# A change to a kernel

A Trainium2 kernel in Tile for eight cores. Each change is traced through the code before it is run; then its result is given, and at the end why.

## The inputs

From the reference program:

~~~python
D_MODEL = 1024
BATCH = 1
SEQ = 256
DEPTH = 1
RNN_WIDTH = 512
RNN_BLOCKS = 8
RNN_BLOCK = RNN_WIDTH // RNN_BLOCKS
RNN_CONV = 4
RG_C = 8.0
NSA_HEADS = 8
NSA_KV_HEADS = 2
HEAD_DIM = 64
NSA_GROUP = NSA_HEADS // NSA_KV_HEADS
NSA_WIDTH = NSA_HEADS * HEAD_DIM
KV_WIDTH = NSA_KV_HEADS * HEAD_DIM
N_NSA_BRANCHES = 3
CMP_LEN = 32
CMP_STRIDE = 16
CMP_HIDDEN = 128
SEL_LEN = 64
SEL_TOPK = 16
WINDOW = 512
Q_BLOCK = 128
SC_WIDTH = 512
SC_CONV = 3
N_MIXERS = 3
N_GROUPS = 4
EXPERTS_PER_GROUP = 8
N_EXPERTS = N_GROUPS * EXPERTS_PER_GROUP
EXPERT_HIDDEN = 256
TOPK_IN_GROUP = 2
IN_SPLITS = (RNN_WIDTH, RNN_WIDTH, NSA_WIDTH) + (KV_WIDTH,) * 6 + (NSA_HEADS * N_NSA_BRANCHES,) + (SC_WIDTH,) * 3 + (N_MIXERS * D_MODEL,)
IN_WIDTH = sum(IN_SPLITS)
RMS_EPS = 1e-6
NEG_INF = -1e30
FORCE_SCORE = 1e6
kernel_name = 'hybrid_rglru_nsa_shortconv_hmoe'
~~~

The reference program's inputs, by name, type and shape, before any split over the cores:

~~~text
x: bfloat16 [1, 256, 1024]
mix_norm: bfloat16 [1, 1024]
w_in: bfloat16 [1, 1024, 6936]
rnn_conv_w: bfloat16 [1, 4, 512]
rnn_conv_b: bfloat16 [1, 512]
rg_wa: bfloat16 [1, 8, 64, 64]
rg_ba: bfloat16 [1, 8, 64]
rg_wx: bfloat16 [1, 8, 64, 64]
rg_bx: bfloat16 [1, 8, 64]
rg_lambda: bfloat16 [1, 512]
cmp_pe: bfloat16 [1, 2, 32, 64]
cmp_w1: bfloat16 [1, 2, 2048, 128]
cmp_b1: bfloat16 [1, 2, 128]
cmp_w2: bfloat16 [1, 2, 128, 64]
cmp_b2: bfloat16 [1, 2, 64]
q_norm: bfloat16 [1, 64]
k_norm: bfloat16 [1, 3, 64]
sc_conv_w: bfloat16 [1, 3, 512]
w_rnn_out: bfloat16 [1, 512, 1024]
w_nsa_out: bfloat16 [1, 512, 1024]
w_sc_out: bfloat16 [1, 512, 1024]
w_out: bfloat16 [1, 1024, 1024]
ffn_norm: bfloat16 [1, 1024]
router_group_w: bfloat16 [1, 1024, 4]
router_group_b: bfloat16 [1, 4]
router_expert_w: bfloat16 [1, 1024, 32]
router_expert_b: bfloat16 [1, 32]
exp_w_gate: bfloat16 [1, 32, 1024, 256]
exp_w_up: bfloat16 [1, 32, 1024, 256]
exp_w_down: bfloat16 [1, 32, 256, 1024]
~~~

## The kernel

This version passes the check below. Lines that stand in the diff are not repeated here, as marked.

~~~python
from concourse import mybir, bass
from concourse.masks import make_identity
F = mybir.dt.float32
B = mybir.dt.bfloat16
ACT = mybir.ActivationFunctionType
ALU = mybir.AluOpType
AX = mybir.AxisListType
SH = ("core_a", "core_b", "hbm")
GROUP = [list(range(8))]
EPS = 1e-6
def input_shard_spec():
    return {
        "rnn_conv_w": (None, None, SH), "rnn_conv_b": (None, SH),
        "rg_wa": (None, SH, None, None), "rg_ba": (None, SH, None),
        "rg_wx": (None, SH, None, None), "rg_bx": (None, SH, None),
        "rg_lambda": (None, SH), "sc_conv_w": (None, None, SH),
        "w_rnn_out": (None, None, SH), "w_nsa_out": (None, None, SH),
        "w_sc_out": (None, None, SH), "w_out": (None, None, SH),
        "ffn_norm": (None, SH), "router_group_w": (None, SH, None),
        "router_expert_w": (None, SH, None),
        "exp_w_gate": (None, SH, None, None), "exp_w_up": (None, SH, None, None),
        "exp_w_down": (None, SH, None, None),
    }
def kernel(tc, ins, outs):
    nc = tc.nc
    V, S, G, T = nc.vector, nc.scalar, nc.gpsimd, nc.tensor
    out = outs[0]
    w_in = ins["w_in"][0]
    pid = nc.sync.partition_id()
# ... lines 30 to 39 stand in the diff
        V.tensor_copy(idf[:], idb[:])
        onef = tile([128, 128], F, "onef")
        V.memset(onef[:], 1.0)
        oneb = tile([128, 128], B, "oneb")
        V.memset(oneb[:], 1.0)
        blk = tile([128, 128], F, "blk")
        V.memset(blk[:], 0.0)
        V.memset(blk[0:64, 0:64], 1.0)
        V.memset(blk[64:128, 64:128], 1.0)
        mneg = tile([128, 128], B, "mneg")
        V.memset(mneg[:], 0.0)
        G.affine_select(out=mneg[:], in_=mneg[:], compare_op=ALU.is_ge, fill=-1e30, base=0, pattern=[[-1, 128]], channel_multiplier=1)
        ups = tile([128, 128], B, "ups")
        V.memset(ups[:], 1.0)
        G.affine_select(out=ups[:], in_=ups[:], compare_op=ALU.is_gt, fill=0.0, base=0, pattern=[[1, 128]], channel_multiplier=-1)
        mc = tile([128, 2, 15], F, "mc")
        V.memset(mc[:], 0.0)
        G.affine_select(out=mc[:], in_=mc[:], compare_op=ALU.is_ge, fill=-1e30, base=-31, pattern=[[128, 2], [-16, 15]], channel_multiplier=1)
        anym = tile([128, 2], F, "anym")
        V.memset(anym[:], 1.0)
        G.affine_select(out=anym[:], in_=anym[:], compare_op=ALU.is_ge, fill=0.0, base=-31, pattern=[[128, 2]], channel_multiplier=1)
        ioti = tile([128, 256], mybir.dt.int32, "ioti")
        G.iota(ioti[:], pattern=[[1, 256]], base=0, channel_multiplier=0)
        iot = tile([128, 256], F, "iot")
# ... lines 64 to 73 stand in the diff
            for dst, off, n in specs:
# ... lines 75 to 88 stand in the diff
        nc.sync.dma_start(out=wo[0:64], in_=ins["w_rnn_out"][0].rearrange("(r p) c -> p r c", p=64))
        nc.sync.dma_start(out=wo[64:128], in_=ins["w_sc_out"][0].rearrange("(r p) c -> p r c", p=64))
        nc.sync.dma_start(out=won[:], in_=ins["w_nsa_out"][0].rearrange("(r p) c -> p r c", p=64))
        wout = tile([128, 8, 128], B, "wout")
# ... lines 93 to 98 stand in the diff
        for e in range(4):
# ... lines 100 to 144 stand in the diff
        dg = tile([128, 2, 128], F, "dg")
        rbp = ps("rbp")
        for a in range(2):
            V.tensor_scalar(dg[:, a], idf[:], rst[:, a:a + 1], None, ALU.mult)
            T.matmul(rbp[:, 128 * a:128 * a + 128], lhsT=onef[:], rhs=dg[:, a], start=True, stop=True)
        rbc = tile([128, 256], F, "rbc")
        V.tensor_copy(rbc[:], rbp[:, 0:256])
        gcf = tile([128, 8], F, "gcf")
        V.tensor_copy(gcf[:], gcol[:])
        xhi = tile([128, 8, 256], B, "xhi")
# ... lines 155 to 168 stand in the diff
        T.transpose(prp[:, 0:79], PR[0:79, :], idb[0:79, 0:79])
        PT = tile([128, 79], F, "PT")
        V.tensor_copy(PT[:], prp[:, 0:79])
        def pc(i, lo=0, hi=128):
            return PT[lo:hi, i:i + 1]
        lam = tile([64, 4], F, "lam")
        hb = tile([64, 2], F, "hb")
        V.tensor_scalar(hb[:], PT[0:64, 69:71], 0.5, None, ALU.mult)
        V.tensor_scalar(lam[:, 0:1], pc(71, 0, 64), -1.0, None, ALU.mult)
        V.tensor_tensor(lam[:, 1:2], lam[:, 0:1], pc(71, 0, 64), ALU.min)
        S.activation(lam[:, 1:2], lam[:, 1:2], ACT.Exp)
        S.activation(lam[:, 1:2], lam[:, 1:2], ACT.Ln, bias=1.0)
        V.scalar_tensor_tensor(lam[:, 2:3], lam[:, 0:1], 0.0, lam[:, 1:2], ALU.max, ALU.add)
        V.tensor_scalar(lam[:, 2:3], lam[:, 2:3], 4.0, None, ALU.mult)
        V.tensor_scalar(lam[:, 3:4], lam[:, 2:3], -1.0, None, ALU.mult)
        def proj(name, cols, lo=False, dst=None, rows=slice(0, 128)):
            p = ps(name) if dst is None else dst
            n = 16 if lo else 8
            for k in range(8):
                T.matmul(p[rows, 0:256], lhsT=cols(k), rhs=xhi[:, k], start=k == 0, stop=k == n - 1)
            if lo:
# ... lines 190 to 203 stand in the diff
            S.activation(sq[:], p[:, 0:256], ACT.Square)
            sp = ps("ss" + nm)
            T.matmul(sp[:, 0:256], lhsT=blk[:], rhs=sq[:], start=True, stop=True)
            rs = tile([128, 256], F, "rs" + nm)
# ... lines 208 to 228 stand in the diff
        rysh = tile([128, 256], F, "rysh")
        S.copy(rysh[:], p6[:, 0:256])
        ci = tile([128, 259], F, "ci")
        V.memset(ci[:, 0:3], 0.0)
        S.copy(ci[0:64, 3:259], p5[0:64, 0:256])
        V.tensor_tensor(ci[64:128, 3:259], p5[64:128, 0:256], rysh[64:128, :], ALU.mult)
        p7 = ps("p7")
        for k in range(8):
            T.matmul(p7[64:128, 0:256], lhsT=w_rs[:, k, 256:320], rhs=xhi[:, k], start=k == 0, stop=k == 7)
        cv = tile([128, 256], F, "cv")
        V.tensor_scalar(cv[:], ci[:, 0:256], pc(64), pc(68), ALU.mult, ALU.add)
        for i in range(1, 4):
            V.scalar_tensor_tensor(cv[:], ci[:, i:i + 256], pc(64 + i), cv[:], ALU.mult, ALU.add)
        V.tensor_tensor(RS[64:128, :], p7[64:128, 0:256], cv[64:128, :], ALU.mult)
        ub = tile([64, 256], B, "ub")
        V.tensor_copy(ub[:], cv[0:64, :])
# ... lines 245 to 250 stand in the diff
            p = ps(f"pcm{j}")
            for l in range(16):
                T.matmul(p[:, 0:17], lhsT=cw1[:, j, l], rhs=kc2[j][:, 2 * l:2 * l + 257:16], start=l == 0, stop=l == 15)
            V.tensor_tensor(bt[:, j:j + 1], p[:, 16:17], pc(77 + j), ALU.add)
            z = tile([128, 15], F, f"cz{j}")
            V.tensor_scalar(z[:], p[:, 0:15], bt[:, j:j + 1], None, ALU.add)
            z2 = tile([128, 15], F, f"cz2{j}")
            V.tensor_tensor(z2[:], z[:], z[:], ALU.mult)
            V.tensor_scalar(z2[:], z2[:], 0.044715, 1.0, ALU.mult, ALU.add)
            V.tensor_tensor(z2[:], z2[:], z[:], ALU.mult)
            S.activation(z2[:], z2[:], ACT.Exp, scale=-2 * 0.7978845608028654)
            V.tensor_scalar(z2[:], z2[:], 1.0, None, ALU.add)
            V.reciprocal(z2[:], z2[:])
            V.tensor_tensor(hid[:, j, 0:15], z2[:], z[:], ALU.mult)
        pk = ps("pk")
        T.matmul(pk[0:64, 0:15], lhsT=cw2[:, 0], rhs=hid[:, 0, 0:15], start=True, stop=True)
        kcp = tile([64, 15], F, "kcp")
        V.tensor_scalar(kcp[:], pk[0:64, 0:15], pc(75, 0, 64), None, ALU.add)
        ksq = tile([64, 15], F, "ksq")
        V.tensor_tensor(ksq[:], kcp[:], kcp[:], ALU.mult)
        pk2 = ps("pk2")
        T.matmul(pk2[0:64, 0:15], lhsT=blk[0:64, 0:64], rhs=ksq[:], start=True, stop=True)
        krs = tile([64, 15], F, "krs")
        S.activation(krs[:], pk2[0:64, 0:15], ACT.Ln, scale=1.0 / 64, bias=epst[0:64])
        S.activation(krs[:], krs[:], ACT.Exp, scale=-0.5)
        kcn = tile([64, 15], F, "kcn")
        V.scalar_tensor_tensor(kcn[:], kcp[:], pc(74, 0, 64), krs[:], ALU.mult, ALU.mult)
        pvc = ps("pvc")
        T.matmul(pvc[0:15, 0:64], lhsT=hid[:, 1, 0:15], rhs=cw2[:, 1], start=True, stop=False)
        T.matmul(pvc[0:15, 0:64], lhsT=oneb[0:1, 0:15], rhs=b2r[:], start=False, stop=True)
        vc = tile([15, 64], B, "vc")
        V.tensor_copy(vc[:], pvc[0:15, 0:64])
        mx = tile([128, 2, 3], F, "mx")
        nm = tile([128, 2, 3], F, "nm")
# ... lines 285 to 295 stand in the diff
        scm = tile([128, 2, 15], F, "scm")
        for a in range(2):
            T.matmul(sp[:, 16 * a:16 * a + 15], lhsT=qn[0:64, 128 * a:128 * a + 128], rhs=kcn[:], start=True, stop=True)
        V.tensor_tensor(scm[:], sp[:, 0:32].rearrange("p (a c) -> p a c", a=2)[:, :, 0:15], mc[:], ALU.add)
        V.reduce_max(mx[:, :, 0], scm[:], axis=AX.X)
        V.tensor_scalar(nm[:, :, 1:3], mx[:, :, 1:3], -0.125, None, ALU.mult)
        V.tensor_scalar(nm[:, :, 0:1], mx[:, :, 0:1], -0.125, None, ALU.mult)
        for a in range(2):
            sc[0, a] = scm[:, a]
        P = {}
        fac = tile([128, 2, 3], F, "fac")
        for j in (1, 2, 0):
            for a in range(2):
                n = 15 if j == 0 else 128 * (a + 1)
                P[j, a] = tile([128, n], B, f"P{j}{a}")
                S.activation(P[j, a][:], sc[j, a], ACT.Exp, scale=0.125, bias=nm[:, a, j:j + 1], accum_out=sm[:, a, j:j + 1])
            V.scalar_tensor_tensor(fac[:, :, j], ge[:, :, j], 1.0, sm[:, :, j], ALU.add, ALU.mult)
            V.reciprocal(fac[:, :, j], fac[:, :, j])
            if j == 0:
                V.tensor_tensor(fac[:, :, 0], fac[:, :, 0], anym[:], ALU.mult)
# ... lines 316 to 327 stand in the diff
            T.transpose(pct[0:15, 128 * a:128 * a + 128], P[0, a][:], idb[:])
        V.tensor_copy(PTc[:], pct[0:15, 0:256])
        yp = ps("yp")
        for a in range(2):
            o = yp[0:64, 128 * a:128 * a + 128]
            mine = [(i, j, kb) for i, (j, aa, kb) in enumerate(blocks) if aa == a]
            for n, (i, j, kb) in enumerate(mine):
                T.matmul(o, lhsT=vt[:, kb, 64 * (j - 1):64 * j], rhs=PTs[:, i], start=n == 0, stop=False)
# ... lines 336 to 369 stand in the diff
            i0 = cc.remote_dma_broadcast_einops(RSa[:], RS[:], remote_sem=cc.sems[0], repeat="R p f -> S p R f")
            i1 = cc.remote_dma_broadcast_einops(YNa[:], YN[:], remote_sem=cc.sems[1], repeat="R p f -> S p R f")
            cc.wait_inc(cc.sems[0], i0, acquire=[RSa[:]])
            cc.wait_inc(cc.sems[1], i1, acquire=[YNa[:]])
        acc = tile([128, 256], F, "acc")
        tmp = [tile([128, 256], F, f"tmp{j}") for j in range(2)]
        mg = tile([128, 256], B, "mg")
        pj = [ps("pj0"), ps("pj2"), ps("pj1")]
        for r in range(8):
            T.matmul(pj[0][:, 0:256], lhsT=wo[0:64, r], rhs=RSa[0:64, r], start=r == 0, stop=r == 7)
            T.matmul(pj[1][:, 0:256], lhsT=wo[64:128, r], rhs=RSa[64:128, r], start=r == 0, stop=r == 7)
        for r in range(8):
            T.matmul(pj[2][:, 0:256], lhsT=won[:, r], rhs=YNa[:, r], start=r == 0, stop=r == 7)
        V.scalar_tensor_tensor(acc[:], tg[:, 0], 1.0, pj[0][:, 0:256], ALU.add, ALU.mult)
        V.scalar_tensor_tensor(tmp[0][:], tg[:, 2], 1.0, pj[1][:, 0:256], ALU.add, ALU.mult)
        G.tensor_tensor(acc[:], acc[:], tmp[0][:], ALU.add)
        V.scalar_tensor_tensor(tmp[1][:], tg[:, 1], 1.0, pj[2][:, 0:256], ALU.add, ALU.mult)
        V.tensor_tensor(mg[:], acc[:], tmp[1][:], ALU.add)
        Ma = tile([128, 8, 256], B, "Ma")
        with tc.collective(replica_groups=GROUP, shared_outs=[Ma[:]], sems=1) as cc:
            i0 = cc.remote_dma_broadcast_einops(Ma[:], mg[:], remote_sem=cc.sems[0], repeat="R p f -> S p R f")
            cc.wait_inc(cc.sems[0], i0, acquire=[Ma[:]])
        x2 = tile([128, 2, 128], F, "x2")
        pay = tile([128, 2, 101], F, "pay")
        payb = pay[:].bitcast(B)
        s37 = tile([128, 2, 37], F, "s37")
        fgf = tile([128, 1], F, "fgf")
        V.tensor_copy(fgf[:], fg[:])
        wrf = tile([128, 36], F, "wrf")
        V.tensor_scalar(wrf[:], wr[:], fgf[:], None, ALU.mult)
        px = ps("px")
        for a in range(2):
            o = px[:, 128 * a:128 * a + 128]
            for r in range(8):
                T.matmul(o, lhsT=Ma[:, r, 128 * a:128 * a + 128], rhs=wout[:, r], start=r == 0, stop=r == 7)
            V.scalar_tensor_tensor(x2[:, a], o, 0.5, xown[:, a], ALU.mult, ALU.add)
            S.activation(junk[:, 0:128], x2[:, a], ACT.Square, accum_out=s37[:, a, 36:37])
            V.tensor_tensor(payb[:, a, 0:128], x2[:, a], fgb[:], ALU.mult)
        x2T = tile([128, 256], F, "x2T")
        pxt = ps("pxt")
        plg = ps("plg")
        for a in range(2):
            T.transpose(pxt[:, 128 * a:128 * a + 128], x2[:, a], idf[:])
        V.tensor_copy(x2T[:], pxt[:, 0:256])
        for a in range(2):
            T.matmul(plg[:, 64 * a:64 * a + 36], lhsT=x2T[:, 128 * a:128 * a + 128], rhs=wrf[:], start=True, stop=True)
        V.tensor_copy(s37[:, :, 0:36], plg[:, 0:128].rearrange("p (a c) -> p a c", a=2)[:, :, 0:36])
        V.tensor_copy(pay[:, :, 64:101], s37[:])
        pa_ = tile([128, 8, 202], F, "pa_")
        with tc.collective(replica_groups=GROUP, shared_outs=[pa_[:]], sems=1) as cc:
# ... lines 420 to 426 stand in the diff
        S.activation(rs2[:], lg[:, :, 36], ACT.Ln, scale=1.0 / 1024, bias=epst[:])
        S.activation(rs2[:], rs2[:], ACT.Exp, scale=-0.5)
        rbf = tile([128, 36], F, "rbf")
        V.tensor_copy(rbf[:], rb[:])
        for a in range(2):
            V.scalar_tensor_tensor(lg[:, a, 0:36], lg[:, a, 0:36], rs2[:, a:a + 1], rbf[:], ALU.mult, ALU.add)
        gmx = tile([128, 2], F, "gmx")
        V.reduce_max(gmx[:], lg[:, :, 0:4], axis=AX.X)
        og = tile([128, 2, 9], F, "og")
        gv = pidv // 2
        V.tensor_copy(og[:, :, 0:8], lg[:, :, bass.ds(gv * 8 + 4, 8)])
        V.tensor_copy(og[:, :, 8:9], lg[:, :, bass.ds(gv, 1)])
        own = tile([128, 2, 4], F, "own")
        V.tensor_copy(own[:], lg[:, :, bass.ds(pidv * 4 + 4, 4)])
        msk = tile([128, 2], F, "msk")
        V.tensor_tensor(msk[:], og[:, :, 8], gmx[:], ALU.is_ge)
        mskb = tile([128, 2], B, "mskb")
        V.tensor_copy(mskb[:], msk[:])
        gx = tile([128, 2, 4], F, "gx")
        V.tensor_tensor(gx[:], lg[:, :, 0:4], gmx[:].unsqueeze(2).to_broadcast([128, 2, 4]), ALU.subtract)
        S.activation(gx[:], gx[:], ACT.Exp)
        gsum = tile([128, 2], F, "gsum")
        V.reduce_sum(gsum[:], gx[:], axis=AX.X)
        t8 = tile([128, 2, 8], F, "t8")
        for a in range(2):
            V.max(t8[:, a], og[:, a, 0:8])
        ex = tile([128, 2, 5], F, "ex")
        V.tensor_tensor(ex[:, :, 0:4], own[:], t8[:, :, 0:1].to_broadcast([128, 2, 4]), ALU.subtract)
        V.tensor_tensor(ex[:, :, 4:5], t8[:, :, 1:2], t8[:, :, 0:1], ALU.subtract)
        V.tensor_scalar(ex[:], ex[:], 0.0, None, ALU.min)
        S.activation(ex[:], ex[:], ACT.Exp)
        den = tile([128, 2], F, "den")
        V.scalar_tensor_tensor(den[:], ex[:, :, 4], 1.0, gsum[:], ALU.add, ALU.mult)
        V.reciprocal(den[:], den[:])
        cb = tile([128, 2, 4], F, "cb")
        V.tensor_tensor(cb[:], own[:], t8[:, :, 1:2].to_broadcast([128, 2, 4]), ALU.is_ge)
        V.tensor_tensor(cb[:], cb[:], ex[:, :, 0:4], ALU.mult)
        cbb = tile([128, 2, 4], B, "cbb")
        V.tensor_tensor(cbb[:], cb[:], den[:].unsqueeze(2).to_broadcast([128, 2, 4]), ALU.mult)
        pps = ps("pps")
        T.matmul(pps[:, 0:2], lhsT=ups[:], rhs=mskb[:], start=True, stop=False, skip_group_check=True)
        T.matmul(pps[:, 1:2], lhsT=oneb[:], rhs=mskb[:, 0:1], start=False, stop=True, skip_group_check=True)
        pos = tile([128, 2], F, "pos")
        V.tensor_copy(pos[:], pps[:, 0:2])
        T.matmul(pps[:, 2:3], lhsT=oneb[:], rhs=mskb[:, 0:1], start=True, stop=False, skip_group_check=True)
        T.matmul(pps[:, 2:3], lhsT=oneb[:], rhs=mskb[:, 1:2], start=False, stop=True, skip_group_check=True)
        cnti = tile([128, 1], mybir.dt.int32, "cnti")
        V.tensor_copy(cnti[:], pps[:, 2:3])
        sel = tile([128, 2, 2, 128], B, "sel")
        xn = tile([128, 2, 8, 128], B, "xn")
        for a in range(2):
# ... lines 478 to 484 stand in the diff
            selT = tile([128, 2, 128], B, f"selT{h}")
            cbs = tile([128, 4, 128], B, f"cbs{h}")
            for kk in range(2):
                p = ps(f"pg{h}{kk}")
                for k in range(4):
                    for a in range(2):
                        T.matmul(p[:, 128 * k:128 * k + 128], lhsT=xn[:, a, 4 * kk + k], rhs=sel[:, h, a], start=a == 0, stop=a == 1)
                (V.tensor_copy if kk == 0 else S.copy)(xs[:, 4 * kk:4 * kk + 4].rearrange("p a b -> p (a b)"), p[:])
            p = ps(f"pst{h}", B)
            for a in range(2):
                T.transpose(p[:, 128 * a:128 * a + 128], sel[:, h, a], idb[:])
            V.tensor_copy(selT[:].rearrange("p a b -> p (a b)"), p[:, 0:256])
            p = ps(f"pcb{h}")
            for e in range(4):
                for a in range(2):
                    T.matmul(p[:, 128 * e:128 * e + 128], lhsT=cbb[:, a, e:e + 1].to_broadcast([128, 128]), rhs=sel[:, h, a], start=a == 0, stop=a == 1)
            V.tensor_copy(cbs[:].rearrange("p a b -> p (a b)"), p[:])
            pd = [ps(f"pd{h}0"), ps(f"pd{h}1")]
            for e in range(4):
                pgu = ps(f"pgu{h}{e}")
                for i, w in enumerate((wg, wu)):
                    for f in range(2):
                        o = pgu[:, 256 * i + 128 * f:256 * i + 128 * f + 128]
                        for k in range(8):
                            T.matmul(o, lhsT=w[e][:, k, 128 * f:128 * f + 128], rhs=xs[:, k], start=k == 0, stop=k == 7)
                sl = tile([128, 256], B, f"sl{h}{e}")
                S.activation(sl[:], pgu[:, 0:256], ACT.Silu)
                hd = tile([128, 2, 128], B, f"hd{h}{e}")
                V.tensor_tensor(hd[:].rearrange("p a b -> p (a b)"), sl[:], pgu[:, 256:512], ALU.mult)
                V.tensor_tensor(hd[:], hd[:], cbs[:, e].unsqueeze(1).to_broadcast([128, 2, 128]), ALU.mult)
                for f in range(2):
                    for c in range(2):
                        T.matmul(pd[c][:], lhsT=hd[:, f], rhs=wd[e][:, f, 512 * c:512 * c + 512], start=e == 0 and f == 0, stop=e == 3 and f == 1)
            ys = tile([128, 1024], B, f"ys{h}")
            V.tensor_copy(ys[:, 0:512], pd[0][:])
            S.copy(ys[:, 512:1024], pd[1][:])
            for a in range(2):
                for c in range(2):
                    p = ps(f"psc{h}{a}{c}")
                    T.matmul(p[:], lhsT=selT[:, a], rhs=ys[:, 512 * c:512 * c + 512], start=True, stop=True)
                    o = gt[:, 4 * c:4 * c + 4, a]
                    pv = p[:].rearrange("p (s f) -> p s f", s=4)
                    if h == 0:
                        (V.tensor_copy if c == 0 else S.copy)(o, pv)
# ... lines 529 to 534 stand in the diff
        yr = tile([128, 256], B, "yr")
        with tc.collective(replica_groups=GROUP, shared_outs=[yr[:]], shared_ins=[gt[:]], sems=1) as cc:
            i0 = cc.remote_dma_broadcast_einops(yr[:], gt[:].rearrange("p s a f -> p s (a f)"), remote_sem=cc.sems[0], reduce="R p S f -> S p f", op=ALU.add)
            cc.wait_inc(cc.sems[0], i0, acquire=[yr[:]], acquire_for_writing=[gt[:]])
        yo = tile([128, 2, 128], B, "yo")
        V.tensor_tensor(yo[:], yr[:].rearrange("p (a f) -> p a f", a=2), x2[:], ALU.add)
        ya = tile([128, 2, 8, 128], B, "ya")
        with tc.collective(replica_groups=GROUP, shared_outs=[ya[:]], sems=1) as cc:
            i0 = cc.remote_dma_broadcast_einops(ya[:], yo[:], remote_sem=cc.sems[0], repeat="R p a f -> S p a R f")
            cc.wait_inc(cc.sems[0], i0, acquire=[ya[:]])
        nc.sync.dma_start(out=out[0].rearrange("(a p) d -> p a d", p=128), in_=ya[:].rearrange("p a r f -> p a (r f)"))
~~~

## The check

Each version is built for the chip and then run in the instruction-level simulator with its race detector on. The run must end, and the outputs must be finite and agree with the reference within bounds. A version can fail by a data race, a semaphore race, a deadlock, NaN or inf, wrong values, a read of memory that it has not written, or a refusal by the build. The simulator fills memory that was never written with NaN and refuses most reads of bytes that still belong to an earlier tile. Tile gives a tile its slot at its first write; tiles of one tag take their slots in the order in which the code first writes them, while other ready work may be reordered; a deadlock over slots is found when the kernel is built.

## Change 1, to the kernel above

~~~diff
--- before.py
+++ after.py
@@ -30,10 +30,16 @@
     pidv = nc.vector.partition_id()
     grp = pid // 4
     with tc.sbuf_pool(name="sb", bufs=1) as sb, tc.psum_pool(name="ps", bufs=8) as pp:
+        act_order = tc.manual_schedule(engines={mybir.EngineType.Activation})
+        act_order.__enter__()
         def tile(shape, dt, name):
             return sb.tile(shape, dt, name=name)
         def ps(name, dt=F):
             return pp.tile([128, 512 if dt == F else 1024], dt, name=name, tag="bank", uniquify=True)
+        LNEXP, TANH, SQRT, SILU = "natural_log_exp_and_others", "exp_and_others", "sqrt_and_others", "silu_and_others"
+        S.preload_act_table_set(LNEXP)
+        PR = tile([80, 128], B, "PR")
+        V.memset(PR[:], 0.0)
         idb = tile([128, 128], B, "idb")
         make_identity(nc, idb[:])
         idf = tile([128, 128], F, "idf")
@@ -64,10 +70,24 @@
         V.tensor_copy(iot[:], ioti[:])
         epst = tile([128, 1], F, "epst")
         V.memset(epst[:], EPS)
-        S.preload_act_table_set("natural_log_exp_and_others")
         x_t = tile([128, 2, 1024], B, "x_t")
         for a in range(2):
-            (nc.sync if a == 0 else nc.scalar).dma_start(out=x_t[:, a], in_=ins["x"][0, 128 * a:128 * a + 128])
+            nc.sync.dma_start(out=x_t[:, a], in_=ins["x"][0, 128 * a:128 * a + 128])
+        gcol = tile([128, 8], B, "gcol")
+        G.dma_start(out=gcol[:], in_=ins["mix_norm"][0].rearrange("(p k) -> p k", p=128))
+        G.dma_start(out=PR[72:73, :].rearrange("r (b d) -> r b d", b=2), in_=ins["q_norm"][:, :].unsqueeze(1).to_broadcast([1, 2, 64]))
+        G.dma_start(out=PR[73:74, :], in_=ins["k_norm"][0, 1:3].rearrange("(o a) d -> o (a d)", o=1))
+        G.dma_start(out=PR[64:68, 0:64], in_=ins["rnn_conv_w"][0])
+        G.dma_start(out=PR[65:68, 64:128], in_=ins["sc_conv_w"][0])
+        G.dma_start(out=PR[68:69, 0:64], in_=ins["rnn_conv_b"][:, :])
+        wab = tile([64, 2, 64], B, "wab")
+        S.dma_start(out=PR[69:70, 0:64], in_=ins["rg_ba"][0])
+        S.dma_start(out=PR[70:71, 0:64], in_=ins["rg_bx"][0])
+        S.dma_start(out=PR[71:72, 0:64], in_=ins["rg_lambda"][:, :])
+        S.dma_start(out=PR[0:64, :].rearrange("r (b d) -> r b d", b=2), in_=ins["cmp_pe"][0].rearrange("a l d -> (a l) d").unsqueeze(1).to_broadcast([64, 2, 64]))
+        S.dma_start(out=PR[74:75, 0:64], in_=ins["k_norm"][0, 0:1])
+        S.dma_start(out=PR[75:77, 0:64], in_=ins["cmp_b2"][0])
+        S.dma_start(out=PR[77:79, :], in_=ins["cmp_b1"][0])
         wk = w_in.rearrange("(p k) c -> p k c", p=128)
         def load_cols(name, specs, tot):
             t = tile([128, 8, tot], B, name)
@@ -75,14 +95,20 @@
                 nc.sync.dma_start(out=t[:, :, dst:dst + n], in_=wk[:, :, bass.ds(off, n)])
             return t
         w_qk = load_cols("w_qk", [(0, pid * 64 + 1024, 64), (64, grp * 64 + 1792, 64), (128, grp * 64 + 2048, 64)], 192)
-        w_cv = load_cols("w_cv", [(0, grp * 64 + 1536, 64), (64, grp * 64 + 1664, 64)], 128)
-        w_v = load_cols("w_v", [(0, grp * 64 + 1920, 64), (64, grp * 64 + 2176, 64), (128, pid * 3 + 2304, 3)], 131)
         w_rs = load_cols("w_rs", [(0, pid * 64, 64), (64, pid * 64 + 2840, 64),
                                   (128, pid * 64 + 512, 64), (192, pid * 64 + 3352, 64),
                                   (256, pid * 64 + 2328, 64)], 320)
+        w_cv = load_cols("w_cv", [(0, grp * 64 + 1536, 64), (64, grp * 64 + 1664, 64)], 128)
+        w_v = load_cols("w_v", [(0, grp * 64 + 1920, 64), (64, grp * 64 + 2176, 64), (128, pid * 3 + 2304, 3)], 131)
+        nc.sync.dma_start(out=wab[:, 0], in_=ins["rg_wa"][0, 0])
+        nc.sync.dma_start(out=wab[:, 1], in_=ins["rg_wx"][0, 0])
         cw1 = tile([128, 2, 16, 128], B, "cw1")
         for j in range(2):
             nc.sync.dma_start(out=cw1[:, j], in_=ins["cmp_w1"][0, j].rearrange("(l p) f -> p l f", p=128))
+        cw2 = tile([128, 2, 64], B, "cw2")
+        nc.sync.dma_start(out=cw2[:], in_=ins["cmp_w2"][0].rearrange("a f d -> f a d"))
+        b2r = tile([1, 64], B, "b2r")
+        nc.sync.dma_start(out=b2r[:], in_=ins["cmp_b2"][0, 1:2])
         w_mg = load_cols("w_mg", [(128 * j, pid * 128 + 3864 + 1024 * j, 128) for j in range(3)], 384)
         wo = tile([128, 8, 128], B, "wo")
         won = tile([64, 8, 128], B, "won")
@@ -93,6 +119,16 @@
         nc.sync.dma_start(out=wout[:], in_=ins["w_out"][0].rearrange("(r p) c -> p r c", p=128))
         xown = tile([128, 2, 128], B, "xown")
         nc.sync.dma_start(out=xown[:], in_=ins["x"][0].rearrange("(a p) d -> p a d", p=128)[:, :, bass.ds(pid * 128, 128)])
+        fg = tile([128, 1], B, "fg")
+        nc.sync.dma_start(out=fg[:], in_=ins["ffn_norm"][0].rearrange("(p k) -> p k", p=128))
+        fgb = tile([128, 128], B, "fgb")
+        nc.sync.dma_start(out=fgb[:], in_=ins["ffn_norm"][0].partition_broadcast(128))
+        wr = tile([128, 36], B, "wr")
+        nc.sync.dma_start(out=wr[:, 0:4], in_=ins["router_group_w"][0])
+        nc.sync.dma_start(out=wr[:, 4:36], in_=ins["router_expert_w"][0])
+        rb = tile([128, 36], B, "rb")
+        nc.sync.dma_start(out=rb[:, 0:4], in_=ins["router_group_b"][0].partition_broadcast(128))
+        nc.sync.dma_start(out=rb[:, 4:36], in_=ins["router_expert_b"][0].partition_broadcast(128))
         wg = [tile([128, 8, 256], B, f"wg{e}") for e in range(4)]
         wu = [tile([128, 8, 256], B, f"wu{e}") for e in range(4)]
         wd = [tile([128, 2, 1024], B, f"wd{e}") for e in range(4)]
@@ -100,45 +136,11 @@
             nc.sync.dma_start(out=wg[e][:], in_=ins["exp_w_gate"][0, e].rearrange("(k p) c -> p k c", p=128))
             nc.sync.dma_start(out=wu[e][:], in_=ins["exp_w_up"][0, e].rearrange("(k p) c -> p k c", p=128))
             nc.sync.dma_start(out=wd[e][:], in_=ins["exp_w_down"][0, e].rearrange("(t p) c -> p t c", p=128))
-        gcol = tile([128, 8], B, "gcol")
-        G.dma_start(out=gcol[:], in_=ins["mix_norm"][0].rearrange("(p k) -> p k", p=128))
-        PR = tile([80, 128], B, "PR")
-        G.memset(PR[:], 0.0)
-        for c in (0, 64):
-            G.dma_start(out=PR[0:64, c:c + 64], in_=ins["cmp_pe"][0].rearrange("a l d -> (a l) d"))
-            G.dma_start(out=PR[72:73, c:c + 64], in_=ins["q_norm"][:, :])
-        G.dma_start(out=PR[73:74, 0:64], in_=ins["k_norm"][0, 1:2])
-        G.dma_start(out=PR[73:74, 64:128], in_=ins["k_norm"][0, 2:3])
-        G.dma_start(out=PR[74:75, 0:64], in_=ins["k_norm"][0, 0:1])
-        G.dma_start(out=PR[64:68, 0:64], in_=ins["rnn_conv_w"][0])
-        G.dma_start(out=PR[65:68, 64:128], in_=ins["sc_conv_w"][0])
-        G.dma_start(out=PR[68:69, 0:64], in_=ins["rnn_conv_b"][:, :])
-        G.dma_start(out=PR[69:70, 0:64], in_=ins["rg_ba"][0])
-        G.dma_start(out=PR[70:71, 0:64], in_=ins["rg_bx"][0])
-        G.dma_start(out=PR[71:72, 0:64], in_=ins["rg_lambda"][:, :])
-        G.dma_start(out=PR[75:77, 0:64], in_=ins["cmp_b2"][0])
-        G.dma_start(out=PR[77:79, :], in_=ins["cmp_b1"][0])
-        wab = tile([64, 2, 64], B, "wab")
-        G.dma_start(out=wab[:, 0], in_=ins["rg_wa"][0, 0])
-        G.dma_start(out=wab[:, 1], in_=ins["rg_wx"][0, 0])
-        cw2 = tile([128, 2, 64], B, "cw2")
-        G.dma_start(out=cw2[:], in_=ins["cmp_w2"][0].rearrange("a f d -> f a d"))
-        b2r = tile([1, 64], B, "b2r")
-        G.dma_start(out=b2r[:], in_=ins["cmp_b2"][0, 1:2])
-        fg = tile([128, 1], B, "fg")
-        G.dma_start(out=fg[:], in_=ins["ffn_norm"][0].rearrange("(p k) -> p k", p=128))
-        fgb = tile([128, 128], B, "fgb")
-        G.dma_start(out=fgb[:], in_=ins["ffn_norm"][0:1].partition_broadcast(128) if False else ins["ffn_norm"][0].partition_broadcast(128))
-        wr = tile([128, 36], B, "wr")
-        G.dma_start(out=wr[:, 0:4], in_=ins["router_group_w"][0])
-        G.dma_start(out=wr[:, 4:36], in_=ins["router_expert_w"][0])
-        rb = tile([128, 36], B, "rb")
-        G.dma_start(out=rb[:, 0:4], in_=ins["router_group_b"][0].partition_broadcast(128))
-        G.dma_start(out=rb[:, 4:36], in_=ins["router_expert_b"][0].partition_broadcast(128))
         ss = tile([128, 2], F, "ss")
         junk = tile([128, 1024], B, "junk")
-        for a in range(2):
-            S.activation(junk[:], x_t[:, a], ACT.Square, accum_out=ss[:, a:a + 1])
+        junk2 = tile([128, 1024], B, "junk2")
+        V.scalar_tensor_tensor(junk2[:], x_t[:, 0], 1.0, x_t[:, 0], ALU.mult, ALU.mult, accum_out=ss[:, 0:1])
+        S.activation(junk[:], x_t[:, 1], ACT.Square, accum_out=ss[:, 1:2])
         rst = tile([128, 2], F, "rst")
         S.activation(rst[:], ss[:], ACT.Ln, scale=1.0 / 1024, bias=epst[:])
         S.activation(rst[:], rst[:], ACT.Exp, scale=-0.5)
@@ -155,14 +157,14 @@
         xlo = tile([128, 8, 256], B, "xlo")
         xf = tile([128, 8, 256], F, "xf")
         xk = x_t[:].rearrange("p a (d k) -> p a k d", k=8)
+        xps = [ps(f"xp{k}", B) for k in range(4)]
         for k in range(8):
-            if k % 4 == 0:
-                xp = ps(f"xp{k}", B)
             for a in range(2):
-                c = (k % 4) * 256 + 128 * a
-                T.transpose(xp[:, c:c + 128], xk[:, a, k], idb[:])
-            c = (k % 4) * 256
-            V.scalar_tensor_tensor(xf[:, k], xp[:, c:c + 256], gcf[:, k:k + 1], rbc[:], ALU.mult, ALU.mult)
+                c = (k % 2) * 256 + 128 * a
+                T.transpose(xps[k // 2][:, c:c + 128], xk[:, a, k], idb[:])
+        for k in range(8):
+            c = (k % 2) * 256
+            V.scalar_tensor_tensor(xf[:, k], xps[k // 2][:, c:c + 256], gcf[:, k:k + 1], rbc[:], ALU.mult, ALU.mult)
             S.copy(xhi[:, k], xf[:, k])
             G.tensor_tensor(xlo[:, k], xf[:, k], xhi[:, k], ALU.subtract)
         prp = ps("prp", B)
@@ -190,14 +192,9 @@
                 for k in range(8):
                     T.matmul(p[rows, 0:256], lhsT=cols(k), rhs=xlo[:, k], start=False, stop=k == 7)
             return p
-        wqq = tile([128, 8, 2, 64], B, "wqq")
-        V.tensor_copy(wqq[:], w_qk[:, :, 0:64].unsqueeze(2).to_broadcast([128, 8, 2, 64]))
-        wcc = tile([128, 2, 8, 2, 64], B, "wcc")
-        for j in range(2):
-            V.tensor_copy(wcc[:, j], w_cv[:, :, 64 * j:64 * j + 64].unsqueeze(2).to_broadcast([128, 8, 2, 64]))
         qn = tile([128, 256], F, "qn")
         kn = tile([128, 256], F, "kn")
-        for nm, cols, gi, dst in (("q", lambda k: wqq[:, k].rearrange("p a b -> p (a b)"), 72, qn),
+        for nm, cols, gi, dst in (("q", lambda k: w_qk[:, k, 0:64].unsqueeze(1).to_broadcast([128, 2, 64]), 72, qn),
                                   ("k", lambda k: w_qk[:, k, 64:192], 73, kn)):
             p = proj("pr" + nm, cols, lo=True)
             sq = tile([128, 256], F, "sq" + nm)
@@ -208,21 +205,6 @@
             S.activation(rs[:], sp[:, 0:256], ACT.Ln, scale=1.0 / 64, bias=epst[:])
             S.activation(rs[:], rs[:], ACT.Exp, scale=-0.5)
             V.scalar_tensor_tensor(dst[:], p[:, 0:256], pc(gi), rs[:], ALU.mult, ALU.mult)
-        kc2 = [tile([128, 288], B, f"kc2{j}") for j in range(2)]
-        for j in range(2):
-            p = proj(f"pc{j}", lambda k: wcc[:, j, k].rearrange("p a b -> p (a b)"))
-            V.tensor_copy(kc2[j][0:64, 0:256], p[0:64, 0:256])
-            V.tensor_copy(kc2[j][64:128, 0:255], p[64:128, 1:256])
-            V.tensor_copy(kc2[j][0:64, 256:288], PT[0:64, 32 * j:32 * j + 32])
-            V.tensor_copy(kc2[j][64:128, 255:287], PT[64:128, 32 * j:32 * j + 32])
-        vt = tile([128, 2, 128], B, "vt")
-        ge = tile([128, 2, 3], F, "ge")
-        for a in range(2):
-            p = ps(f"pv{a}")
-            for k in range(8):
-                T.matmul(p[:, 0:131], lhsT=xhi[:, k, 128 * a:128 * a + 128], rhs=w_v[:, k], start=k == 0, stop=k == 7)
-            V.tensor_copy(vt[:, a], p[:, 0:128])
-            S.activation(ge[:, a], p[:, 128:131], ACT.Exp, scale=-1.0)
         RS = tile([128, 256], B, "RS")
         p5 = proj("p5", lambda k: w_rs[:, k, 0:128])
         p6 = proj("p6", lambda k: w_rs[:, k, 128:256])
@@ -245,6 +227,48 @@
         pri = ps("pri")
         for j in range(2):
             T.matmul(pri[0:64, 256 * j:256 * j + 256], lhsT=wab[:, j], rhs=ub[:], start=True, stop=True)
+        S.preload_act_table_set(TANH)
+        Tr = tile([64, 2, 256], F, "Tr")
+        for j in range(2):
+            S.activation(Tr[:, j], pri[0:64, 256 * j:256 * j + 256], ACT.Tanh, scale=0.5, bias=hb[:, j:j + 1])
+        aa_ = tile([64, 256], F, "aa_")
+        S.activation(aa_[:], Tr[:, 0], ACT.Exp, scale=lam[:, 3:4], bias=lam[:, 3:4])
+        st = tile([64, 256], F, "st")
+        S.activation(st[:], Tr[:, 0], ACT.Tanh, scale=lam[:, 2:3], bias=lam[:, 2:3])
+        m2 = tile([64, 256], F, "m2")
+        V.tensor_tensor(m2[:], aa_[:], aa_[:], ALU.mult)
+        V.scalar_tensor_tensor(m2[:], m2[:], 1.0, st[:], ALU.add, ALU.mult)
+        iu = tile([64, 256], F, "iu")
+        V.scalar_tensor_tensor(iu[:], Tr[:, 1], 1.0, cv[0:64, :], ALU.add, ALU.mult)
+        ry = rysh[0:64, :]
+        gl = tile([64, 256], F, "gl")
+        G.tensor_tensor(gl[:], ry, ry, ALU.mult)
+        V.tensor_scalar(gl[:], gl[:], 0.044715, 1.0, ALU.mult, ALU.add)
+        G.tensor_tensor(gl[:], gl[:], ry, ALU.mult)
+        S.activation(gl[:], gl[:], ACT.Tanh, scale=0.7978845608028654)
+        V.scalar_tensor_tensor(gl[:], gl[:], 1.0, ry, ALU.add, ALU.mult)
+        S.preload_act_table_set(SQRT)
+        S.activation(m2[:], m2[:], ACT.Sqrt, scale=0.25)
+        V.tensor_tensor(iu[:], iu[:], m2[:], ALU.mult)
+        hh = tile([64, 256], F, "hh")
+        V.tensor_tensor_scan(hh[:], aa_[:], iu[:], 0.0, ALU.mult, ALU.add)
+        V.scalar_tensor_tensor(RS[0:64, :], hh[:], 0.5, gl[:], ALU.mult, ALU.mult)
+        S.preload_act_table_set(LNEXP)
+        kc2 = [tile([128, 288], B, f"kc2{j}") for j in range(2)]
+        for j in range(2):
+            p = proj(f"pc{j}", lambda k: w_cv[:, k, 64 * j:64 * j + 64].unsqueeze(1).to_broadcast([128, 2, 64]))
+            V.tensor_copy(kc2[j][0:64, 0:256], p[0:64, 0:256])
+            V.tensor_copy(kc2[j][64:128, 0:255], p[64:128, 1:256])
+            V.tensor_copy(kc2[j][0:64, 256:288], PT[0:64, 32 * j:32 * j + 32])
+            V.tensor_copy(kc2[j][64:128, 255:287], PT[64:128, 32 * j:32 * j + 32])
+        vt = tile([128, 2, 128], B, "vt")
+        ge = tile([128, 2, 3], F, "ge")
+        for a in range(2):
+            p = ps(f"pv{a}")
+            for k in range(8):
+                T.matmul(p[:, 0:131], lhsT=xhi[:, k, 128 * a:128 * a + 128], rhs=w_v[:, k], start=k == 0, stop=k == 7)
+            V.tensor_copy(vt[:, a], p[:, 0:128])
+            S.activation(ge[:, a], p[:, 128:131], ACT.Exp, scale=-1.0)
         bt = tile([128, 2], F, "bt")
         hid = tile([128, 2, 16], B, "hid")
         for j in range(2):
@@ -285,11 +309,11 @@
         sm = tile([128, 2, 3], F, "sm")
         sc = {}
         for j, r in ((1, 0), (2, 64)):
-            sp = ps(f"s{j}")
             for a in range(2):
-                o = sp[:, 128 * a:128 * a + 128 * (a + 1)]
+                sp = ps(f"s{j}{a}")
+                o = sp[:, 0:128 * (a + 1)]
                 T.matmul(o, lhsT=qn[r:r + 64, 128 * a:128 * a + 128], rhs=kn[r:r + 64, 0:128 * (a + 1)], start=True, stop=False)
-                T.matmul(sp[:, 256 * a:256 * a + 128], lhsT=idb[:], rhs=mneg[:], start=False, stop=True)
+                T.matmul(sp[:, 128 * a:128 * a + 128], lhsT=idb[:], rhs=mneg[:], start=False, stop=True)
                 sc[j, a] = o
                 V.reduce_max(mx[:, a, j:j + 1], o, axis=AX.X)
         sp = ps("s0")
@@ -316,12 +340,13 @@
             for a in range(2):
                 V.tensor_scalar(P[j, a][:], P[j, a][:], fac[:, a, j:j + 1], None, ALU.mult)
         PTs = tile([128, 6, 128], B, "PTs")
-        ptp = ps("ptp", B)
         blocks = [(j, a, kb) for j in (1, 2) for a in range(2) for kb in range(a + 1)]
-        for i, (j, a, kb) in enumerate(blocks):
-            T.transpose(ptp[:, 128 * i:128 * i + 128], P[j, a][:, 128 * kb:128 * kb + 128], idb[:])
-            if i % 3 == 2:
-                V.tensor_copy(PTs[:, i - 2:i + 1].rearrange("p a b -> p (a b)"), ptp[:, 128 * (i - 2):128 * (i + 1)])
+        for j in (1, 2):
+            ptp = ps(f"ptp{j}", B)
+            for i, (jj, a, kb) in enumerate(blocks):
+                if jj == j:
+                    T.transpose(ptp[:, 128 * (i % 3):128 * (i % 3) + 128], P[j, a][:, 128 * kb:128 * kb + 128], idb[:])
+            V.tensor_copy(PTs[:, 3 * (j - 1):3 * j].rearrange("p a b -> p (a b)"), ptp[:, 0:384])
         pct = ps("pct", B)
         PTc = tile([15, 256], B, "PTc")
         for a in range(2):
@@ -336,34 +361,12 @@
             T.matmul(o, lhsT=vc[:], rhs=PTc[:, 128 * a:128 * a + 128], start=False, stop=True)
         YN = tile([64, 256], B, "YN")
         V.tensor_copy(YN[:], yp[0:64, 0:256])
-        Tr = tile([64, 2, 256], F, "Tr")
-        for j in range(2):
-            S.activation(Tr[:, j], pri[0:64, 256 * j:256 * j + 256], ACT.Tanh, scale=0.5, bias=hb[:, j:j + 1])
-        aa_ = tile([64, 256], F, "aa_")
-        S.activation(aa_[:], Tr[:, 0], ACT.Exp, scale=lam[:, 3:4], bias=lam[:, 3:4])
-        st = tile([64, 256], F, "st")
-        S.activation(st[:], Tr[:, 0], ACT.Tanh, scale=lam[:, 2:3], bias=lam[:, 2:3])
-        m2 = tile([64, 256], F, "m2")
-        V.tensor_tensor(m2[:], aa_[:], aa_[:], ALU.mult)
-        V.scalar_tensor_tensor(m2[:], m2[:], 1.0, st[:], ALU.add, ALU.mult)
-        iu = tile([64, 256], F, "iu")
-        V.scalar_tensor_tensor(iu[:], Tr[:, 1], 1.0, cv[0:64, :], ALU.add, ALU.mult)
-        ry = rysh[0:64, :]
-        gl = tile([64, 256], F, "gl")
-        G.tensor_tensor(gl[:], ry, ry, ALU.mult)
-        V.tensor_scalar(gl[:], gl[:], 0.044715, 1.0, ALU.mult, ALU.add)
-        G.tensor_tensor(gl[:], gl[:], ry, ALU.mult)
-        S.activation(gl[:], gl[:], ACT.Tanh, scale=0.7978845608028654)
-        V.scalar_tensor_tensor(gl[:], gl[:], 1.0, ry, ALU.add, ALU.mult)
+        S.preload_act_table_set(TANH)
         tg = tile([128, 3, 256], F, "tg")
         for j in range(3):
             p = proj(f"pm{j}", lambda k: w_mg[:, k, 128 * j:128 * j + 128])
             S.activation(tg[:, j], p[:, 0:256], ACT.Tanh, scale=0.5)
-        S.activation(m2[:], m2[:], ACT.Sqrt, scale=0.25)
-        V.tensor_tensor(iu[:], iu[:], m2[:], ALU.mult)
-        hh = tile([64, 256], F, "hh")
-        V.tensor_tensor_scan(hh[:], aa_[:], iu[:], 0.0, ALU.mult, ALU.add)
-        V.scalar_tensor_tensor(RS[0:64, :], hh[:], 0.5, gl[:], ALU.mult, ALU.mult)
+        S.preload_act_table_set(LNEXP)
         RSa = tile([128, 8, 256], B, "RSa")
         YNa = tile([64, 8, 256], B, "YNa")
         with tc.collective(replica_groups=GROUP, shared_outs=[RSa[:], YNa[:]], sems=2) as cc:
@@ -420,7 +423,6 @@
             i0 = cc.remote_dma_broadcast_einops(pa_[:], pay[:].rearrange("p a c -> p (a c)"), remote_sem=cc.sems[0], repeat="R p f -> S p R f")
             cc.wait_inc(cc.sems[0], i0, acquire=[pa_[:]])
         pav = pa_[:].bitcast(B).rearrange("p r (a c) -> p r a c", a=2)
-        S.preload_act_table_set("natural_log_exp_and_others")
         lg = tile([128, 2, 37], F, "lg")
         V.tensor_reduce(lg[:], pa_[:].rearrange("p r (a c) -> p a c r", a=2)[:, :, 64:101], axis=AX.X, op=ALU.add)
         rs2 = tile([128, 2], F, "rs2")
@@ -478,7 +480,7 @@
             for h in range(2):
                 V.tensor_scalar(sel[:, h, a], iot[:, 128 * h:128 * h + 128], pos[:, a:a + 1], msk[:, a:a + 1], ALU.is_equal, ALU.mult)
             V.tensor_scalar(xn[:, a], pav[:, :, a, 0:128], rs2[:, a:a + 1], None, ALU.mult)
-        S.preload_act_table_set("silu_and_others")
+        S.preload_act_table_set(SILU)
         gt = tile([128, 8, 2, 128], B, "gt")
         def moe_pass(h):
             xs = tile([128, 8, 128], B, f"xs{h}")
@@ -529,6 +531,7 @@
                     else:
                         V.tensor_tensor(o, pv, o, ALU.add)
         moe_pass(0)
+        act_order.__exit__(None, None, None)
         cnt = nc.values_load(cnti[0:1, 0:1], engines=(mybir.EngineType.PE, mybir.EngineType.Activation, mybir.EngineType.DVE), min_val=0, max_val=256)
         with tc.If(cnt > 128):
             moe_pass(1)
~~~

### Trace

1. The diff, hunk by hunk.
 - Lines 30: `act_order` opens a manual schedule for Activation. The table names are defined, LNEXP is preloaded, and `PR` gets a `V.memset`.
 - Lines 64: both x loads go on sync. The `gcol` and `PR` loads move up, split between G and S, and some are merged by broadcast. `wab` is declared.
 - Lines 75, 93: `w_rs` moves before `w_cv`. `wab`, `cw2`, `b2r`, `fg`, `fgb`, `wr` and `rb` load on sync.
 - Lines 100: the old loads leave. Half of the square sum becomes `V.scalar_tensor_tensor` with `accum_out`, and `junk2` is new.
 - Lines 155: four `xps` banks replace two `xp` banks.
 - Lines 190, 208: `wqq` and `wcc` go, and stationary operands become broadcast views. `kc2`, `vt` and `ge` move down.
 - Lines 245, 336: the RG-LRU block moves up, with table preloads around it.
 - Lines 285, 316: score banks become one per (j, a), and `ptp` becomes one per j.
 - Lines 420, 478, 529: one preload is removed, SILU is named, and the manual schedule exits after `moe_pass(0)`.

2. `PR` coverage. `V.memset(PR[:], 0.0)` covers rows 0 to 79. `cmp_pe` gives [64, 64], broadcast to [64, 2, 64], so each row is written in both 64-column halves. Row 72 receives `q_norm` twice. Row 73 receives `k_norm[0, 1:3]` flattened to 128 values, branch 1 in columns 0 to 63 and branch 2 in 64 to 127, as the two removed lines did. Rows 64 to 68, 69, 70, 71, 74, 75-76 and 77-78 match the removed lines. Destinations are pairwise disjoint. All follow the memset by tracked dependencies, and the transpose reads `PR[0:79]` after them. No byte is unwritten.

3. Loads moved from G to S and sync. The Trainium skill's DMA page says a casting DMA must issue from GpSimd. Does any moved load cast? Every destination is B. The code widens such tiles afterwards (`fgf`, `rbf`, `gcf`), and `x`, `w_in` and the expert weights already load on sync into B tiles. `k_norm`, split between G and S, goes into one tile of B. The printed lines show no F input. No cast is visible, so this closes.

4. The square sum. `V.scalar_tensor_tensor(junk2[:], x_t[:, 0], 1.0, x_t[:, 0], ALU.mult, ALU.mult, accum_out=ss[:, 0:1])` forms (x·1)·x, and the accumulator goes to an F column. Both SBUF inputs start at partition 0, so no quadrant mismatch arises. ACT writes `ss[:, 1:2]`, a different column, and the Ln reads both under tracked dependencies. Would the accumulator reduce by add or by op1? The Trainium skill does not say for this form. The intent is a sum, and no printed line contradicts it. A residual risk stays here.

5. `xps`. For k=0, a=0: bank 0, c=0; k=0, a=1: c=128; k=1: c=256 and 384. For k=4: bank 2, c=0. For k=7, a=1: bank 3, c=384, ending at column 512 of 1024. Reads use `xps[k // 2][:, c:c + 256]` with c 0 or 256, the same columns. With `rbp` there are at most five banks live. Nothing accumulates in these transposes, so a bit clear harms nothing.

6. Broadcast stationary operands. `w_qk[:, k, 0:64].unsqueeze(1).to_broadcast([128, 2, 64])` has partition dim 128 and free dims [0, 2], [1, 64], which is 128 columns. That equals the removed `wqq` copy, column m holding weight m mod 64. The kernel already uses a zero-step stationary operand in `cbb[:, a, e:e + 1].to_broadcast([128, 128])`. The new one has one more free dim, which an access pattern can hold. `w_cv` with 64·j gives the same contents as `wcc`. The lambda is called before j changes. The value is right; acceptance of three dims is a small residue.

7. The moved RG-LRU block. Its reads are `pri`, `hb`, `lam`, `cv` and `rysh`. `hb` and `lam` are made after `PT`; `rysh` and `cv` after `p6` and `p5`; `RS[64:128]` is written earlier and `RS[0:64]` here. `wab` is loaded early on sync. All producers precede under the same names. `G.tensor_tensor` touches only SBUF, so the PSUM ban does not apply.

8. Activation tables. The Trainium skill's ScalarE page warns that a function missing from the active set gives garbage. In code order: LNEXP covers Square, Ln, Exp and copies up to `pri`; TANH is `exp_and_others`, which lists exp and tanh, covering `Tr`, `aa_`, `st`, `gl`; SQRT covers the single Sqrt; LNEXP then covers `ge`, the compression Exp, `krs` and the `P` Exps; TANH covers `tg`; LNEXP covers the x2 Square, `rs2`, `gx` and `ex`; SILU covers the expert pass. The removed router preload is replaced by the one after `tg`. The manual schedule keeps ACT in this order, and each function lies in the set before it. `moe_pass(1)` uses Silu and copies only, after the exit.

9. Slots under a fixed ACT order. Could ACT wait on a bank whose release lies later on ACT? Code order is itself a feasible order if live banks never pass eight. After `pri`, its readers `Tr[:, 0]` and `Tr[:, 1]` now come before any new bank. In attention the live banks are s10, s11, s20, s21 and s0, five in all, released by the `P` Exps before `ptp1`, `ptp2`, `pct`, `yp`. In the expert pass `pd` holds two, plus `pgu`. First writes follow code order, and ACT instructions wait only on earlier ones. The S DMAs wait on the V memset, which needs nothing from ACT. No cycle.

10. Scores. a=0: `o = sp[:, 0:128]`, mask at 0:128. a=1: `o = sp[:, 0:256]`, mask at 128:256, the diagonal block. The mask matmul has `start=False` on columns just written, so it adds, and only one accumulation group sits in each bank. `sc[j, a]` keeps the right view; `sp` is then rebound to `s0`, which the column reads use.

11. `ptp`. j=1 takes i=0,1,2 into columns 0, 128, 256; j=2 takes i=3,4,5 into the same columns of a second bank. Copies go to `PTs[:, 0:3]` and `PTs[:, 3:6]`. The later use `PTs[:, i]` agrees. The comprehension's j does not leak.

12. Space: `junk2` adds 2 KiB per partition while `wqq` and `wcc` free 2 and 4 KiB, so the total falls.

13. Weighing. No fault was followed to a failure. The riskiest new access is the V accumulation into `ss[:, 0:1]`, closed by its F destination and the Ln that reads both columns afterwards; next is the three-dim stationary view. The ACT order closes on eight banks against five live. The forecast is a pass.

Verdict before the run: it passes the check (chance of passing: 77 in 100).

### Result

The version was refused by the build.

~~~text
AssertionError: matmul: the stationary operand (lhsT) lowers to [[1536, 128], [0, 2], [1, 64]], which must be a [K, M] pattern with exactly one free dimension (got 3 dims including the partition dim); slice or rearrange lhsT so its free dims merge (the compiler back end: "RHS AP can only have one free dimension")
~~~

## Trying a fix

The message refuses a `lhsT` that lowers to `[[1536, 128], [0, 2], [1, 64]]`. One row of `w_qk` is 8 · 192 = 1536 elements, so the operand is the new q lambda, `w_qk[:, k, 0:64].unsqueeze(1).to_broadcast([128, 2, 64])`: 128 partitions, a zero step taken twice, then 64 columns. The two free dims do not merge, since the step of 0 is not 64. The view in `cbb` has a single free dim with step 0, so it is no precedent. The change set this off by dropping `wqq`; the `w_cv` lambda that replaced `wcc` has the same form and would be refused next. The stationary operand needs 128 contiguous columns. Loading the q group twice in `w_qk` and each 64-column group twice in `w_cv` supplies them without bringing the copies back, and the k slice then moves to 128:256.

~~~diff
--- before.py
+++ after.py
@@ -95,9 +95,9 @@
                 nc.sync.dma_start(out=t[:, :, dst:dst + n], in_=wk[:, :, bass.ds(off, n)])
             return t
-        w_qk = load_cols("w_qk", [(0, pid * 64 + 1024, 64), (64, grp * 64 + 1792, 64), (128, grp * 64 + 2048, 64)], 192)
+        w_qk = load_cols("w_qk", [(0, pid * 64 + 1024, 64), (64, pid * 64 + 1024, 64), (128, grp * 64 + 1792, 64), (192, grp * 64 + 2048, 64)], 256)
         w_rs = load_cols("w_rs", [(0, pid * 64, 64), (64, pid * 64 + 2840, 64),
                                   (128, pid * 64 + 512, 64), (192, pid * 64 + 3352, 64),
                                   (256, pid * 64 + 2328, 64)], 320)
-        w_cv = load_cols("w_cv", [(0, grp * 64 + 1536, 64), (64, grp * 64 + 1664, 64)], 128)
+        w_cv = load_cols("w_cv", [(0, grp * 64 + 1536, 64), (64, grp * 64 + 1536, 64), (128, grp * 64 + 1664, 64), (192, grp * 64 + 1664, 64)], 256)
         w_v = load_cols("w_v", [(0, grp * 64 + 1920, 64), (64, grp * 64 + 2176, 64), (128, pid * 3 + 2304, 3)], 131)
         nc.sync.dma_start(out=wab[:, 0], in_=ins["rg_wa"][0, 0])
@@ -195,6 +195,6 @@
         qn = tile([128, 256], F, "qn")
         kn = tile([128, 256], F, "kn")
-        for nm, cols, gi, dst in (("q", lambda k: w_qk[:, k, 0:64].unsqueeze(1).to_broadcast([128, 2, 64]), 72, qn),
-                                  ("k", lambda k: w_qk[:, k, 64:192], 73, kn)):
+        for nm, cols, gi, dst in (("q", lambda k: w_qk[:, k, 0:128], 72, qn),
+                                  ("k", lambda k: w_qk[:, k, 128:256], 73, kn)):
             p = proj("pr" + nm, cols, lo=True)
             sq = tile([128, 256], F, "sq" + nm)
@@ -257,5 +257,5 @@
         kc2 = [tile([128, 288], B, f"kc2{j}") for j in range(2)]
         for j in range(2):
-            p = proj(f"pc{j}", lambda k: w_cv[:, k, 64 * j:64 * j + 64].unsqueeze(1).to_broadcast([128, 2, 64]))
+            p = proj(f"pc{j}", lambda k: w_cv[:, k, 128 * j:128 * j + 128])
             V.tensor_copy(kc2[j][0:64, 0:256], p[0:64, 0:256])
             V.tensor_copy(kc2[j][64:128, 0:255], p[64:128, 1:256])
~~~

Every stationary slice of `w_qk` and `w_cv` is now 128 adjacent columns, one free dim; the q slice and the `w_cv` slices hold what `wqq` and `wcc` held. The tiles grow by 1 and 2 KiB per partition; with `junk2` at 2 KiB and the 6 KiB copies gone, the total stays 1 KiB below the passing kernel. Three more loads run on sync. The build stopped early, so a later fault, in the Activation schedule or the accumulator form, may still be hidden. Chance of passing: 75 in 100.

The patched version passed the check.

The run confirms that the build accepts the new slices and that the check passes; the patched version was not run on a chip. The patch cures the fault and keeps the removal of the V copies, at the price of three extra loads and 3 KiB. "The stationary operand needs 128 contiguous columns" is too strong: one free dim is enough, as the step-0 view of `cbb` shows. That `w_cv` "would be refused next" was not run alone.

## Why change 1 failed

The deciding rule is the build's own: outside the DoubleRow modes, a stationary operand must lower to a [K, M] pattern with exactly one free dimension, whatever other operands may hold. Before the change, `wqq` and `wcc` met it: V stored the doubled columns contiguously, and `rearrange("p a b -> p (a b)")` merged each slice into one free dim. The broadcast view was then only a source of `V.tensor_copy`, a pattern that the passing build accepts.

On a chip. The build refuses this version, so no program exists and nothing reaches a chip.

The trace in hindsight. Step 6 went wrong. It found the right place and the right shape, then wrote "The new one has one more free dim, which an access pattern can hold." That carried the general capacity of access patterns over to the stationary operand, and its precedent in `cbb` had only one free dim. The passing code pointed the other way: it paid two tiles and three V copies, then flattened each slice, and every other `lhsT` printed has one free dim.

Step 12 counted the freed 2 and 4 KiB correctly, yet never asked why those copies existed. Step 13 ranked the stationary view second among its risks and still forecast a pass. Its first risk, the accumulator form of step 4, did no harm: the patched version keeps that line and passes. Step 9's count of five banks holds in code order; only its release is loose, because `s0` is freed by the `scm` addition on V and not by a `P` Exp. This does not bear on the result.

To carry over. When a change gives a matmul a new `lhsT` view, such as a broadcast in place of a copy, write out its [step, count] pairs and check that the free dims merge into one; a step 0 dim outside a step 1 dim does not.
